# A change to a kernel

A Trainium2 kernel in Tile. Each change is traced through the code before it is run; then its result is given, and at the end why.

## The inputs

From the reference program:

~~~python
D_MODEL = 1024
BATCH = 1
SEQ = 512
DEPTH = 1
CTX_LEN = 256
GRID_W = 64
D_FOURIER = D_MODEL // 2
FOURIER_GROUPS = 4
FOURIER_GROUP_DIM = D_FOURIER // FOURIER_GROUPS
D_REC = D_MODEL - D_FOURIER
REC_HEADS = 4
REC_HEAD_DIM = D_REC // REC_HEADS
CHUNK = 64
SUB_CHUNK = 16
N_EXPERTS = 16
EC_CAPACITY_FACTOR = 2
D_EXPERT = 2816
NORM_EPS = 1e-6
D_IN = D_FOURIER + 5 * D_REC
N_ADA = 6
kernel_name = "hybrid_fnet_hgrn2_ec_moe_dit"
_drawn_inputs = setup_inputs
def setup_inputs(seed: int = 0) -> dict:
    key = jax.random.key(seed)
    ks = jax.random.split(key, 20)
    nrm = lambda k, shape, s: jax.random.normal(k, shape, jnp.float32) * s
    D = D_MODEL
    return {
        "x": nrm(ks[0], (BATCH, SEQ, D), 1.0),
        "c": nrm(ks[1], (BATCH, D), 1.0),
        "ctx": nrm(ks[2], (BATCH, CTX_LEN, D), 1.0),
        "c_ctx": nrm(ks[3], (D,), 1.0),
        "w_ada": nrm(ks[4], (DEPTH, D, N_ADA * D), 0.5 * D ** -0.5),
        "b_ada": nrm(ks[5], (DEPTH, N_ADA * D), 0.01),
        "g_mix": 1.0 + nrm(ks[6], (DEPTH, D), 0.02),
        "w_in": nrm(ks[7], (DEPTH, D, D_IN), D ** -0.5),
        "w_fourier": nrm(ks[8], (DEPTH, FOURIER_GROUPS, FOURIER_GROUP_DIM, FOURIER_GROUP_DIM), FOURIER_GROUP_DIM ** -0.5),
        "lb_logits": nrm(ks[9], (DEPTH + 1, 2, D_REC), 0.5),
        "g_rec": 1.0 + nrm(ks[10], (DEPTH, D_REC), 0.02),
        "w_out": nrm(ks[11], (DEPTH, D, D), D ** -0.5),
        "g_ffn": 1.0 + nrm(ks[12], (DEPTH, D), 0.02),
        "w_router": nrm(ks[13], (DEPTH, D, N_EXPERTS), D ** -0.5),
        "w_exp_gate": nrm(ks[14], (DEPTH, N_EXPERTS, D, D_EXPERT), D ** -0.5),
        "w_exp_up": nrm(ks[15], (DEPTH, N_EXPERTS, D, D_EXPERT), D ** -0.5),
        "w_exp_down": nrm(ks[16], (DEPTH, N_EXPERTS, D_EXPERT, D), D_EXPERT ** -0.5),
        "g_final": 1.0 + nrm(ks[17], (D,), 0.02),
    }
def setup_inputs(seed=0):
    import zlib
    import numpy as np
    out = dict(_drawn_inputs(seed))
    spreads = {}
    factors = {'ctx': 8.0,
     'c_ctx': 8.0,
     'b_ada': 5.599,
     'g_mix': 8.0,
     'lb_logits': 8.0,
     'g_rec': 8.0,
     'g_ffn': 8.0,
     'g_final': 2.871}
    for name, (base, spread) in spreads.items():
        noise = np.random.default_rng([zlib.crc32(name.encode()), seed]).standard_normal(out[name].shape)
        drawn = base * np.exp(spread * noise) if base else spread * noise
        out[name] = __import__('jax').numpy.asarray(drawn.astype(out[name].dtype))
    for name, factor in factors.items():
        out[name] = (out[name] * factor).astype(out[name].dtype)
    return out
~~~

## The kernel

This version passes the check below. Parts that the changes do not touch are left out, as marked.

~~~python
from contextlib import ExitStack
import numpy as np
import concourse.bass as bass
from concourse import mybir
from concourse._compat import with_exitstack
from concourse.masks import make_identity
F32 = mybir.dt.float32
F32R = mybir.dt.float32r
BF16 = mybir.dt.bfloat16
I32 = mybir.dt.int32
AF = mybir.ActivationFunctionType
ALU = mybir.AluOpType
AX = mybir.AxisListType
PSUM = bass.MemoryType.PSUM
P = 128
S = 512
CT = 256
D = 1024
NK = D // P
NH = 4
NE = 16
CAP = 64
DE = 2816
HALF = DE // 2
EPS = 1e-6
NROW = HALF // P
NSLOT_L = 7
NSLOT_R = 4
TURN = 3.0
TURN1 = 1.3
INIT_AT = 4
CTXF = 3
C_COND = 0
C_BADA = 16
C_GMIX = 64
C_GFFN = 72
C_GREC = 80
C_LB = 84
C_WR = 100
C_WF = 228
C_SMALL = 740
K_CC = 0
K_SC = 128
K_MASK = 256
K_IOTA = 448
K_TRI = 512
K_ALL = 640
NPOS = S // 2 + 1
NEV = S // 4 + 1
def raw(ap, offset, dims):
    return bass.AP(ap.tensor, ap.offset + offset, [list(ap.ap[0])] + [list(d) for d in dims])
@with_exitstack
def hybrid_kernel(ctx: ExitStack, tc, x, ctxt, small, const, pos, w_ada, b_ada, w_in, w_out,
                  wg, wu, wd, g_final, out):
    nc = tc.nc
    nv, ns, ng, nt = nc.vector, nc.scalar, nc.gpsimd, nc.tensor
    ALL = slice(None)
    EN = mybir.EngineType
    front = ExitStack()
    ps = ctx.enter_context(tc.tile_pool(name="ps", bufs=1, space=PSUM))
    NB = {"acc": 4, "c": 2, "m": 1, "z": 1}
    def bank(tag, name):
        return ps.tile([P, 512], F32, tag=tag, bufs=NB[tag], name=name)
    pz = ctx.enter_context(tc.tile_pool(name="pz", bufs=1, side="left"))
    pk = tc.alloc_tile_pool(name="pk", bufs=1, side="left")
    p1b = tc.alloc_tile_pool(name="p1b", bufs=1, side="left")
    wst = tc.alloc_tile_pool(name="wst", bufs=1, side="right")
    hl = tc.alloc_tile_pool(name="hl", bufs=1, side="right")
    pc = tc.alloc_tile_pool(name="pc", bufs=1, side="left")
    sm = pz.tile([P, C_SMALL], F32, name="sm")
    ns.dma_start(sm, small)
    cst = pz.tile([P, K_ALL], F32, name="cst")
    ns.dma_start(cst, const)
    ident = pz.tile([P, P], F32, name="ident")
    make_identity(nc, ident)
    ones = pz.tile([P, 8], F32, name="ones")
    ng.memset(ones, 1.0)
    mhalf = pz.tile([P, 8], F32, name="mhalf")
    ng.memset(mhalf, -0.5)
    gt2b = pz.tile([P, 512], F32, name="gt2b")
    mask = cst[:, K_MASK:K_MASK + 192].rearrange("p (l t) -> p l t", l=6).bitcast(I32)
    one = ones[:, 0:1]
    def rms_scale(r_out, ss, n, width):
        nv.tensor_scalar(r_out, ss, 1.0 / width, EPS, op0=ALU.mult, op1=ALU.add)
        ng.tensor_tensor(r_out, r_out, mhalf[:, :n], op=ALU.pow)
    xlat = pk.tile([P, 4, D], F32, tag="rows", name="xlat")
    xctx = p1b.tile([P, 2, D], F32, tag="u", name="xctx")
    RB, SB = 4, 4
    def raw_tile(name):
        return wst.tile([P, 2, 512], F32, tag="raw", bufs=RB, name=name)
    def load_seg(col, kk, name):
        w = raw_tile(name)
        nc.sync.dma_start(w, w_in[kk * 256:(kk + 1) * 256, col:col + 512]
                          .rearrange("(a p) f -> p a f", p=P))
        return w
    def split_tile(w, name, low=None):
        wh = wst.tile([P, 2, 512], F32R, tag="wh", bufs=SB, name=f"{name}h")
        wl = wst.tile([P, 2, 512], F32R, tag="wl", bufs=SB, name=f"{name}l")
        ns.copy(wh, w)
        (low or nv).tensor_tensor(wl, w, wh.bitcast(F32), op=ALU.subtract)
        return wh, wl
    def mm3(o, a, b, start, stop):
        nt.matmul(o, lhsT=a[0], rhs=b[0], start=start, stop=False)
        nt.matmul(o, lhsT=a[1], rhs=b[0], start=False, stop=False)
        nt.matmul(o, lhsT=a[0], rhs=b[1], start=False, stop=stop)
    def pick(pair, sl):
        return (pair[0][sl], pair[1][sl])
    for i in range(4):
        nc.sync.dma_start(xlat[:, i, :], x[i * P:(i + 1) * P])
    cs = pz.tile([P, NK, 32], F32, name="cs")
    ng.memset(cs, 0.0)
    cond = sm[:, C_COND:C_COND + 16].rearrange("p (k r) -> p k r", r=2)
    csig = pz.tile([P, NK, 2], F32, name="csig")
# ... lines 114 to 116 left out
    def ada_mm(acc, k, j, w, n):
        nt.matmul(acc[32 * j:32 * j + 32, :n], lhsT=cs[:, k, :], rhs=w,
                  start=(k == 0), stop=(k == NK - 1), tile_position=(0, 32 * j))
    a1 = pz.tile([P, 2, NK], F32, name="a1")
    sh1 = pz.tile([P, 2, NK], F32, name="sh1")
    def ada_first(hf):
        acc = bank("z", f"adaA{hf}")
        hs = slice(hf * 4, hf * 4 + 4)
        for k in range(NK):
            w = wst.tile([P, 2, 512], F32, tag="wh" if k % 2 else "wl", bufs=SB, name=f"adaw{hf}_{k}")
# ... lines 127 to 130 left out
        row = pc.tile([P, 256], F32, tag="gcc", bufs=2, name=f"adar{hf}")
        nv.tensor_copy(row, acc[:, :256])
        tp = bank("m", f"adaT{hf}")
# ... lines 134 to 141 left out
        t = pc.tile([P, 2, 4], F32, tag="adat", bufs=2, name=f"adat{hf}")
# ... lines 143 to 146 left out
    fq = p1b.tile([P, NH, 3, S], F32, tag="fq", name="xT_")
    xT = fq.rearrange("p h a s -> p (h a s)").rearrange("p (k n) -> p k n", n=S + CT)
    ssq = pz.tile([P, 6], F32, name="ssq")
    rr = pz.tile([P, 6], F32, name="rr")
    def norm_rows(i, rows):
        junk = p1b.tile([P, D], F32, tag="gg", name=f"junk{i}")
        ns.activation(junk, rows, AF.Square, accum_out=ssq[:, i:i + 1])
        rms_scale(rr[:, i:i + 1], ssq[:, i:i + 1], 1, D)
        nv.tensor_scalar(rows, rows, rr[:, i:i + 1], None, op0=ALU.mult)
# ... lines 156 to 158 left out
        tp = bank("acc", f"xTp{k}")
# ... lines 160 to 165 left out
    hlA = hl.tile([P, 2, 4, S], F32R, name="hlA")
    hl2 = tc.alloc_tile_pool(name="hl2", bufs=1, side="right")
    hlB = hl2.tile([P, 2, 4, S], F32R, name="hlB")
    def lat(k, sl=ALL):
        t = hlB if k < 4 else hlA
        return (t[:, 0, k % 4, sl], t[:, 1, k % 4, sl])
    hctx = (pc.tile([P, NK, CT], F32R, name="hctx_h"), pc.tile([P, NK, CT], F32R, name="hctx_l"))
    def modulate(k, r):
        src = xT[:, k, :S] if r == 0 else xT[:, k, S:]
        nv.tensor_scalar(src, src, a1[:, r, k:k + 1], sh1[:, r, k:k + 1], op0=ALU.mult, op1=ALU.add)
        hi, lo = lat(k) if r == 0 else pick(hctx, (ALL, k))
        ns.copy(hi, src)
        nv.tensor_tensor(lo, src, hi.bitcast(F32), op=ALU.subtract)
    lbl = sm[:, C_LB:C_LB + 16].rearrange("p (l q) -> p l q", l=2)
    lb = pz.tile([P, 2, NH], F32, name="lb")
    omlb = pz.tile([P, 2, NH], F32, name="omlb")
    lbt = pz.tile([P, 2, 8], F32, name="lbt")
    lbm = pz.tile([P, 8], F32, name="lbm")
# ... lines 184 to 190 left out
    class Segment:
        def __init__(self, name, col, rows, with_ctx, low=None):
            self.name, self.col, self.rows, self.with_ctx = name, col, rows, with_ctx
            self.al, self.low = None, low
            self.loaded = {}
            self.parts = {}
            self.ahead, self.follow = False, None
        def split(self, kk, a):
            if kk not in self.loaded:
                self.load(kk)
            if a == 0:
                self.parts[kk] = [wst.tile([P, 2, 512], F32R, tag=t, bufs=SB, name=f"{self.name}{kk}{t}")
                                  for t in ("wh", "wl")]
            w, (wh, wl) = self.loaded[kk], self.parts[kk]
            ns.copy(wh[:, a], w[:, a])
            ng.tensor_tensor(wl[:, a], w[:, a], wh[:, a].bitcast(F32), op=ALU.subtract)
        def load(self, kk):
            self.loaded[kk] = load_seg(self.col, kk, f"{self.name}{kk}r")
        def units(self, kk):
# ... lines 210 to 218 left out
            for a in range(2):
# ... lines 220 to 237 left out
                elif self.with_ctx:
                    for i in range(4):
                        cb = slice(i * P, (i + 1) * P)
                        mm3(self.ac[i // 2][:, (i % 2) * CT:(i % 2 + 1) * CT],
                            pick(w, (ALL, cb)), pick(hctx, (ALL, k)),
                            st and i % 2 == 0, sp and i % 2 == 1)
                        if i % 2:
                            yield
        def step(self, kk):
            for _ in self.units(kk):
                pass
    class AdaGroup:
        def __init__(self, g):
            self.g, self.acc = g, None
        def step(self, k):
            g = self.g
            if self.acc is None:
                self.acc = bank("z", f"ada{g}")
            w = (adabuf[0][:, 0:2], adabuf[0][:, 2:4], adabuf[1])[k % 3]
            nc.sync.dma_start(w, w_ada[k * P:(k + 1) * P, g * 2048:(g + 1) * 2048]
                              .rearrange("p (a d) -> p a d", a=2))
            for j in range(4):
                ada_mm(self.acc, k, j, w[:, j // 2, (j % 2) * 512:(j % 2 + 1) * 512], 512)
        def finish(self):
            g = self.g
            brow = pc.tile([P, 512], F32, tag="gcc", bufs=2, name=f"brow{g}")
            ng.memset(brow, 0.0)
            for j in range(4):
                c0 = g * 2048 + j * 512
                ng.dma_start(brow[32 * j:32 * j + 1, :], b_ada[:, c0:c0 + 512])
            row = pc.tile([P, 512], F32, tag="gcc", bufs=2, name=f"adag{g}")
            nv.tensor_tensor(row, self.acc, brow, op=ALU.add)
            tp = bank("m", f"adagT{g}")
            for i in range(4):
                nt.transpose(tp[:, i * P:(i + 1) * P], row[:, i * P:(i + 1) * P], ident)
            return row, raw(tp[:], 0, [[32, 4], [P, 4]])
    sq = Segment("q", 512, False, False)
    sff = Segment("ff", 1536, False, True)
    sfb = Segment("fb", 2048, False, True)
    sv = Segment("v", 1024, True, True)
    sg = Segment("g", 2560, False, False, ng)
    su = Segment("u", 0, False, False, ng)
    ada_first(0)
    sq.load(0)
# ... lines 282 to 297 left out
    for k in range(0, NK, 2):
        tp = bank("c", f"xTc{k}")
        for a in range(2):
            for i in range(2):
                nt.transpose(tp[:, (2 * a + i) * P:(2 * a + i + 1) * P],
                             xctx[:, i, (k + a) * P:(k + a + 1) * P], ident)
        (ns.copy if k % 4 else nv.tensor_copy)(xT[:, k:k + 2, S:],
                                               tp.rearrange("p (a n) -> p a n", a=2))
    for k in range(NK):
        modulate(k, 1)
    fq = p1b.tile([P, NH, 3, S], F32, tag="fq", name="fq")
# ... lines 309 to 311 left out
    v_lat = [p1b.tile([P, 512], F32, name=f"v{i}") for i in range(4)]
    s0 = p1b.tile([P, 2, NH, P], F32, name="s0")
    v_ctx = [pc.tile([P, 512], F32, name=f"vc{i}") for i in range(2)]
    fctx = [pc.tile([P, NH, CT], F32, name=f"fctx{d}") for d in range(2)]
    def gates_ctx(d, seg):
        for b in range(2):
            hs = slice(2 * b, 2 * b + 2)
            ns.activation(fctx[d][:, hs, :], seg.ac[b].rearrange("p (h n) -> p h n", h=2), AF.Sigmoid)
            for i in (2 * b, 2 * b + 1):
                nv.tensor_scalar(fctx[d][:, i, :], fctx[d][:, i, :], omlb[:, d, i:i + 1],
                                 lb[:, d, i:i + 1], op0=ALU.mult, op1=ALU.add)
    def gates_lat(d, seg, i):
        ns.activation(fq[:, i, d, :], seg.al[i], AF.Sigmoid)
        nv.tensor_scalar(fq[:, i, d, :], fq[:, i, d, :], omlb[:, d, i:i + 1], lb[:, d, i:i + 1],
                         op0=ALU.mult, op1=ALU.add)
    zero = pc.tile([P, CT], F32, name="zero")
    ng.memset(zero, 0.0)
    def ctx_states(d):
        gs = []
        for b in range(2):
            g = pc.tile([P, 2, CT], F32, tag="gcc", bufs=2, name=f"gcc{d}_{b}")
            ng.memset(g[:, :, CT - 1:CT] if d == 0 else g[:, :, 0:1], 1.0)
            for a in range(2):
                f = fctx[d][:, 2 * b + a, :]
                o, i_ = (g[:, a, CT - 2::-1], f[:, CT - 1:0:-1]) if d == 0 else (g[:, a, 1:], f[:, :CT - 1])
                nv.tensor_tensor_scan(o, i_, zero[:, :CT - 1], 1.0, ALU.mult, ALU.add)
            nv.scalar_tensor_tensor(g, fctx[d][:, 2 * b:2 * b + 2, :], -1.0, g, op0=ALU.add, op1=ALU.mult)
            gs.append(g)
        yield
        for b in range(2):
            tp = bank("m", f"kcT{d}_{b}")
            for a in range(2):
                for n in range(2):
                    nt.transpose(tp[:, (2 * a + n) * P:(2 * a + n + 1) * P], gs[b][:, a, n * P:(n + 1) * P], ident)
            kt = pc.tile([P, 4, P], F32, tag="kct", name=f"kct{d}_{b}")
            ns.copy(kt.rearrange("p a b -> p (a b)"), tp)
            yield
            so = bank("z", f"s0p{d}_{b}")
            for a in range(2):
                h = 2 * b + a
                for n in range(2):
                    nt.matmul(so[:, a * P:(a + 1) * P], lhsT=kt[:, 2 * a + n, :],
                              rhs=v_ctx[n][:, h * P:(h + 1) * P], start=(n == 0), stop=(n == 1))
            ns.activation(s0[:, d, 2 * b:2 * b + 2, :], so[:, :2 * P].rearrange("p (a e) -> p a e", a=2),
                          AF.Copy, scale=-1.0)
            yield
    adabuf = (pk.tile([P, 4, D], F32, tag="rows", name="adabuf0"),
              p1b.tile([P, 2, D], F32, tag="gg", name="adabuf1"))
# ... lines 360 to 364 left out
    for i in range(4):
        ns.copy(v_lat[i], sv.al[i])
    for i in range(2):
        ns.copy(v_ctx[i], sv.ac[i])
    gt1b = pk.tile([P, D], F32, tag="gt1", name="gt1b")
    arow1, atp = ag1.finish()
    sh2 = pz.tile([P, NK], F32, name="sh2")
# ... lines 372 to 384 left out
    a2 = pz.tile([P, NK], F32, name="a2")
    nv.scalar_tensor_tensor(a2.rearrange("p (j i) -> p j i", j=2), atp[:, 0:2, :], 1.0,
                            sm[:, C_GFFN:C_GFFN + 8].rearrange("p (j i) -> p j i", j=2),
                            op0=ALU.add, op1=ALU.mult)
    for j in range(2):
# ... lines 390 to 392 left out
    cst0 = ctx_states(0)
    next(cst0)
    for kk in range(4):
        for n, _ in enumerate(sfb.units(kk)):
            if kk > 0 and n % 8 == 4:
                next(cst0, None)
    for _ in cst0:
        pass
# ... lines 401 to 405 left out
    class Filler:
        def __init__(self):
            self.q = []
            self.due = []
            self.new = []
        def add(self, name, gen):
            self.q.append((name, gen))
        def post(self, fn):
            self.new.append(fn)
        def flush(self):
            for fn in self.due:
                fn()
            self.due, self.new = self.new, []
        def take(self, n):
            c = 0.0
            while n > 0 and self.q:
                try:
                    c = next(self.q[0][1]) or 0.65
                    self.flush()
                    n -= 1
                except StopIteration:
                    self.q.pop(0)
            if not self.q:
                self.flush()
                self.flush()
            return c
        def until(self, name):
            while any(nm == name for nm, _ in self.q):
                self.take(1)
    sg.ahead = su.ahead = True
    sg.follow = su
    for a in range(2):
        sg.split(0, a)
    gg = p1b.tile([P, NH, S], F32, tag="gg", name="gg")
    front.enter_context(tc.manual_schedule(engines={EN.PE, EN.DVE, EN.Activation, EN.Pool}))
    fill = Filler()
    def gate_out(i):
        ns.activation(gg[:, i, :], sg.al[i], AF.Silu)
    def g_units():
        for kk in range(4):
            for n, _ in enumerate(sg.units(kk)):
                if kk == 3 and n >= 4:
                    fill.post(lambda i=n - 4: gate_out(i))
                yield
    fill.add("g", g_units())
    for _ in ctx_states(1):
        fill.take(CTXF)
    pc.release()
    ph = tc.alloc_tile_pool(name="ph", bufs=1, side="left", reuse_waits="tile")
    mr = pk.tile([P, 2, NH, S], F32R, tag="rows", name="mr")
    mrh = [mr[:, 0, h, :] for h in range(NH)]
    mrl = [mr[:, 1, h, :] for h in range(NH)]
    HEADS = {}
    INIT = {}
    def head_init(h):
        f, q = fq[:, h, 0:2, :], fq[:, h, 2, :]
        X = ph.tile([P, 4, S], F32, tag="X", bufs=2, name=f"X{h}")
        kms = {}
        def merge(B, g):
            if g == 0:
                kms[B] = ph.tile([P, S], F32, tag="km", bufs=2, name=f"km{h}_{B}")
            ns.copy(kms[B].rearrange("p (n g b) -> p n g b", g=2, b=B)[:, :, g, :],
                    X[:, 3 * g, :].rearrange("p (n g b) -> p n g b", g=2, b=B)[:, :, g, :])
        ks = ph.tile([P, S], F32, tag="ks", bufs=1, name=f"ks{h}")
        Ts = [f]
        n = S // 2
        while n >= 4:
            Ts.append(ph.tile([P, 2, n], F32, tag=f"T{S // n}", bufs=1 if n >= S // 8 else 2, name=f"T{h}_{S // n}"))
            n //= 2
        def decay(i):
            v = Ts[i].rearrange("p s (n g) -> p s n g", g=2)
            (ng if i < 3 else nv).tensor_tensor(Ts[i + 1], v[:, :, :, 0], v[:, :, :, 1], op=ALU.mult)
        nv.tensor_tensor(X[:, 1, :], f[:, 1, :], q, op=ALU.mult)
        ns.activation(X[:, 0, :], f[:, 0, :], AF.Identity, bias=one, scale=-1.0)
        decay(0)
        decay(1)
        yield
        nv.tensor_tensor(X[:, 2, :], f[:, 0, :], q, op=ALU.mult)
        ns.activation(X[:, 3, :], f[:, 1, :], AF.Identity, bias=one, scale=-1.0)
        decay(2)
        yield
        merge(1, 0)
        merge(1, 1)
        nv.tensor_tensor(ks, X[:, 0, :], X[:, 3, :], op=ALU.add)
        INIT[h] = (X, ks, kms, merge, Ts, decay)
        yield
    def head_scores(h):
        X, ks, kms, merge, Ts, decay = INIT.pop(h)
        f, q = fq[:, h, 0:2, :], fq[:, h, 2, :]
        at = ph.tile([P, 4, P], F32, tag="at", bufs=2, name=f"at{h}")
        dg = ph.tile([P, 4, 32], F32, tag="dg", bufs=2, name=f"dg{h}")
        def quads(l, kf, qf):
            b = bank("c", f"sc{h}_{l}")
            for c in range(4):
                for qd in range(4):
                    t0 = c * P + qd * 32
                    nt.matmul(b[32 * qd:32 * qd + 32, 32 * c:32 * c + 32],
                              lhsT=kf(t0), rhs=qf(t0), start=True, stop=True,
                              tile_position=(0, 32 * qd))
            return b[:, :P].rearrange("p (c t) -> p c t", c=4)
        def take_scores(l, sc):
            if l == 1:
                ns.copy(dg, sc)
            else:
                nv.copy_predicated(dg, mask[:, l][:, None, :].to_broadcast([P, 4, 32]), sc)
        B = 1
        l = 1
        while B < P:
            if B <= 16:
                nb = 16 // B
                km = kms.pop(B)
                sc = quads(l, lambda t0: km[:, t0:t0 + 32],
                           lambda t0: raw(X[:], S + t0, [[2 * B, nb], [S + B, 2], [1, B]]))
                sc0 = quads(0, lambda t0: ks[:, t0:t0 + 32], lambda t0: q[:, t0:t0 + 32]) if B == 1 else None
            else:
                sc = bank("c", f"sc{h}_b{B}")
                nq = P // B
                for c in range(4):
                    for qd in range(nq):
# ... lines 525 to 527 left out
                        nt.matmul(sc[B * qd:B * qd + B, B * c:B * c + B],
                                  lhsT=X[:, ksl, t0:t0 + B], rhs=X[:, qsl, tq:tq + B],
                                  start=True, stop=True, tile_position=(0, B * qd))
            n = S // (2 * B)
            XA = X[:, 0:2, :].rearrange("p s (n g b) -> p s n g b", g=2, b=B)[:, :, :, 0, :]
            XB = X[:, 2:4, :].rearrange("p s (n g b) -> p s n g b", g=2, b=B)[:, :, :, 1, :]
# ... lines 534 to 542 left out
            if B <= 16:
# ... lines 544 to 546 left out
                if B == 16:
                    for qd in range(4):
                        qs = slice(32 * qd, 32 * qd + 32)
                        ns.copy(at[qs, :, 32 * qd:32 * qd + 32], dg[qs])
            else:
                for qd in range(nq):
                    qs = slice(B * qd, B * qd + B)
                    o = B * (qd ^ 1)
                    ns.copy(at[qs, :, o:o + B], sc[qs, :4 * B].rearrange("p (c t) -> p c t", c=4))
            B *= 2
            l += 1
            yield
        HEADS[h] = (X, Ts[7], at)
    def head_out(h):
        X, T, at = HEADS.pop(h)
        hc = slice(h * P, (h + 1) * P)
        st = ph.tile([P, 2, 3, P], F32, tag="st", name=f"st{h}")
        order = ((0, 1, 2), (3, 2, 1))
        kts = []
        for d in range(2):
            tp = bank("mz"[d], f"ktp{h}_{d}")
            for i, c in enumerate(order[d]):
                nt.transpose(tp[:, i * P:(i + 1) * P], X[:, 3 * d, c * P:(c + 1) * P], ident)
            kt = ph.tile([P, 3, P], F32, tag="kt", bufs=2, name=f"kt{h}_{d}")
            ns.copy(kt.rearrange("p a b -> p (a b)"), tp[:, :384])
            kts.append(kt)
        PE[0] += 0.65
        yield
        for d in range(2):
            dp = bank("mz"[d], f"dS{h}_{d}")
            for i, c in enumerate(order[d]):
                nt.matmul(dp[:, i * P:(i + 1) * P], lhsT=kts[d][:, i, :], rhs=v_lat[c][:, hc],
                          start=True, stop=True)
            for i, c in enumerate(order[d]):
                prev = s0[:, d, h, :] if i == 0 else st[:, d, i - 1, :]
                nv.scalar_tensor_tensor(st[:, d, i, :], prev, T[:, d, c:c + 1],
                                        dp[:, i * P:(i + 1) * P], op0=ALU.mult, op1=ALU.add)
        PE[0] += 1.3
        yield
        op = bank("z", f"o{h}")
        for c in range(4):
            oc = op[:, c * P:(c + 1) * P]
            tk = slice(c * P, (c + 1) * P)
            sf = s0[:, 0, h, :] if c == 0 else st[:, 0, c - 1, :]
            sb = s0[:, 1, h, :] if c == 3 else st[:, 1, 2 - c, :]
            nt.matmul(oc, lhsT=at[:, c, :], rhs=v_lat[c][:, hc], start=True, stop=False)
            nt.matmul(oc, lhsT=X[:, 2, tk], rhs=sf, start=False, stop=False)
            nt.matmul(oc, lhsT=X[:, 1, tk], rhs=sb, start=False, stop=True)
            if c % 2:
                if c == 3:
                    TAILS.append(head_tail(h, op))
                PE[0] += 1.3
                yield
    TAILS = []
    def head_tail(h, op):
        y = ph.tile([P, 4, P], F32, tag="y", name=f"y{h}")
        ss = ph.tile([P, 4], F32, tag="oss", name=f"oss{h}")
        rh = ph.tile([P, 4], F32, tag="orr", name=f"orr{h}")
        yield
        for c in range(4):
            ns.activation(y[:, c, :], op[:, c * P:(c + 1) * P], AF.Square, accum_out=ss[:, c:c + 1])
        rms_scale(rh, ss, 4, P)
        yield
        for c in range(4):
            ns.activation(y[:, c, :], op[:, c * P:(c + 1) * P], AF.Copy, scale=rh[:, c:c + 1])
        yield
        yt = op
        for c in range(4):
            nt.transpose(yt[:, c * P:(c + 1) * P], y[:, c, :], ident)
        PE[0] += 0.43
        yield
        tmp = ph.tile([P, S], F32, tag="ytmp", name=f"ytmp{h}")
        nv.scalar_tensor_tensor(tmp, yt, sm[:, C_GREC + h:C_GREC + h + 1], gg[:, h, :],
                                op0=ALU.mult, op1=ALU.mult)
        ns.copy(mrh[h], tmp)
        (nv if h == NH - 1 else ng).tensor_tensor(mrl[h], tmp, mrh[h].bitcast(F32), op=ALU.subtract)
        yield
    raws, wos = {}, {}
    def load_out(k):
        raws[k] = raw_tile(f"wo{k}r")
        nc.sync.dma_start(raws[k].rearrange("p a f -> p (a f)"), w_out[k * P:(k + 1) * P, :])
    def gate_cols(k, a, eng):
        eng.tensor_tensor(raws[k][:, a], raws[k][:, a], gt1b[:, a * 512:(a + 1) * 512], op=ALU.mult)
    def split_high(k, a):
        if a == 0:
            wos[k] = [wst.tile([P, 2, 512], F32R, tag=t, bufs=SB, name=f"wo{k}{t}") for t in ("wh", "wl")]
        ns.copy(wos[k][0][:, a], raws[k][:, a])
    def split_low(k, a, eng):
        wh, wl = wos[k]
        eng.tensor_tensor(wl[:, a], raws[k][:, a], wh[:, a].bitcast(F32), op=ALU.subtract)
    mf = hlA
    mix = [(mf[:, 0, g, :], mf[:, 1, g, :]) for g in range(4)] + [(mrh[h], mrl[h]) for h in range(NH)]
    oacc = {}
    def out_mm(i, k, hf):
        mm3(oacc[i][hf], pick(mix[k], (ALL, slice(i * P, (i + 1) * P))), pick(wos[k], (ALL, hf)),
            k == 0, k == NK - 1)
    FT = {}
    H = S // 2
    def after_u():
        u_sb = p1b.tile([P, NH, S], F32, tag="u", name="u_sb")
        def wo_step(k, n):
            if n in (0, 2):
                gate_cols(k, n // 2, ng)
            elif n in (3, 5):
                split_high(k, n // 4)
            elif n in (4, 6):
                split_low(k, n // 6, ng)
        for kk in range(4):
            for n, _ in enumerate(su.units(kk)):
                if kk == 3 and n >= 4:
                    fill.post(lambda i=n - 4: ns.copy(u_sb[:, i, :], su.al[i]))
                if kk == 2 and n == 0:
                    hl2.release()
                    FT["pt"] = pt = tc.alloc_tile_pool(name="pt", bufs=1, side="right", reuse_waits="tile")
                    ptab = pt.tile([P, 2, 2, NPOS], F32, name="ptab")
                    nc.sync.dma_start(ptab, pos.rearrange("p (a b n) -> p a b n", a=2, b=2))
                if n == 0:
                    load_out(kk)
                if kk > 0:
                    fill.post(lambda k=kk - 1, n=n: wo_step(k, n))
                yield 0.65
        ab = pt.tile([P, 2, 512], F32, name="ab")
        folds, fts, rs, o = {}, {}, {}, {}
        def prep(a):
            pb = bank("acc", f"abp{a}")
            nt.matmul(pb, lhsT=cst[:, K_CC + a * P:K_CC + (a + 1) * P], rhs=sm[:, C_WF:C_WF + 512],
                      start=True, stop=True)
            fill.post(lambda: ns.copy(ab[:, a, :], pb))
        def fold(g, eng):
            u = u_sb[:, g, :]
            fe = pt.tile([P, H], F32, tag="fe", bufs=2, name=f"fe{g}")
            be = pt.tile([P, 2], F32, tag="be", bufs=4, name=f"be{g}")
            ng.memset(fe[:, 0:1], 0.0)
            eng.tensor_tensor(fe[:, 1:], u[:, 1:H], u[:, S - 1:H:-1], op=ALU.add)
            eng.tensor_tensor(u[:, S - 1:H:-1], u[:, 1:H], u[:, S - 1:H:-1], op=ALU.subtract)
            eng.tensor_tensor(be[:, 0:1], u[:, 0:1], u[:, H:H + 1], op=ALU.add)
            eng.tensor_tensor(be[:, 1:2], u[:, 0:1], u[:, H:H + 1], op=ALU.subtract)
            folds[g] = fe, be
        def turned(g):
            fe, u = folds[g][0], u_sb[:, g, :]
            tp = bank("acc", f"fdT{g}")
            for a, src in enumerate((fe[:, :P], fe[:, P:], u[:, H:H + P], u[:, H + P:])):
                nt.transpose(tp[:, a * P:(a + 1) * P], src, ident)
            fts[g] = pt.tile([P, 4, P], F32, tag="fdt", bufs=2, name=f"fdt{g}")
            fill.post(lambda: ns.copy(fts[g].rearrange("p a b -> p (a b)"), tp))
        def positions(g):
            ft, be = fts[g], folds[g][1]
            rs[g] = r = pt.tile([P, 2, NPOS], F32, tag="pq", bufs=2, name=f"pq{g}")
            pps = []
            for a in range(2):
                pp = bank("acc", f"fp{g}_{a}")
                for m in range(2):
                    nt.matmul(pp[:, :NPOS], lhsT=ft[:, 2 * a + m, :], rhs=ptab[:, a, m, :],
                              start=(m == 0), stop=(m == 1))
                pps.append(pp)
            def evict():
                ns.activation(r[:, 0, :NEV], pps[0][:, :NEV], AF.Identity, bias=be[:, 0:1])
                ns.activation(r[:, 0, NEV:], pps[0][:, NEV:NPOS], AF.Identity, bias=be[:, 1:2])
                ns.copy(r[:, 1, :], pps[1][:, :NPOS])
            fill.post(evict)
        def channels(g):
            o[g] = []
            for a in (1, 0):
                pp = bank("acc", f"fo{g}_{a}")
                nt.matmul(pp[:, :NPOS], lhsT=ab[:, a, g * P:(g + 1) * P], rhs=rs[g][:, a, :],
                          start=True, stop=True)
                o[g].append(pp)
            fill.post(lambda: ns.copy(rs[g][:, 1, :], o[g][0][:, :NPOS]))
            fill.post(lambda: out_rows(g))
        def out_rows(g):
            oc, bs = o[g][1], rs[g][:, 1, :]
            tmp = fts[g].rearrange("p a b -> p (a b)")
            nv.tensor_tensor(tmp[:, 0:H + 1:2], oc[:, :NEV], bs[:, :NEV], op=ALU.subtract)
            nv.tensor_tensor(tmp[:, 1:H:2], oc[:, NEV:NPOS], bs[:, NEV:NPOS], op=ALU.subtract)
            nv.tensor_tensor(tmp[:, S - 2:H:-2], oc[:, 1:NEV - 1], bs[:, 1:NEV - 1], op=ALU.add)
            nv.tensor_tensor(tmp[:, S - 1:H:-2], oc[:, NEV:NPOS], bs[:, NEV:NPOS], op=ALU.add)
        def out_split(g, low):
            tmp = fts[g].rearrange("p a b -> p (a b)")
            if low:
                ng.tensor_tensor(mf[:, 1, g, :], tmp, mf[:, 0, g, :].bitcast(F32), op=ALU.subtract)
            else:
                ns.copy(mf[:, 0, g, :], tmp)
        def out(i, k):
            for hf in range(2):
                out_mm(i, k, hf)
                yield 0.65
        prep(0)
        fill.post(lambda: fold(0, nv))
        yield 0.43
        prep(1)
        fill.post(lambda: fold(1, ng))
        yield -0.43
        for g in (0, 2):
            turned(g)
            fill.post(lambda: wo_step(3, 0))
            yield 0.43
            turned(g + 1)
            fill.post(lambda: wo_step(3, 2))
            yield -0.43
            positions(g)
            if g == 0:
                fill.post(lambda: fold(2, nv))
                fill.post(lambda: wo_step(3, 3))
                fill.post(lambda: wo_step(3, 5))
            yield -1.7
            positions(g + 1)
            if g == 0:
                fill.post(lambda: fold(3, ng))
                fill.post(lambda: wo_step(3, 4))
            yield -1.7
            channels(g)
            if g == 0:
                fill.post(lambda: wo_step(3, 6))
            yield -0.85
            channels(g + 1)
            fill.post(lambda: out_split(g, False))
            yield 0.85
            yield 0
            fill.post(lambda: out_split(g, True))
            fill.post(lambda: out_split(g + 1, False))
            yield 0
            fill.post(lambda: out_split(g + 1, True))
            yield -0.1
        for i in range(2):
            oacc[i] = [bank("acc", f"op{i}_{hf}") for hf in range(2)]
        for k in range(4):
            for i in range(2):
                yield from out(i, k)
    fill.add("u", after_u())
    def all_scores():
        for h in range(NH):
            yield from head_scores(h)
            OUTS.append(head_out(h))
    OUTS, INITS = [], []
    def step_outs():
        for lst in (OUTS, TAILS, INITS):
            for g in list(lst):
                if next(g, g) is g:
                    lst.remove(g)
    PE = [0.0]
    def fill_to(t):
        while PE[0] < t and fill.q:
            c = fill.take(1)
            PE[0] += abs(c)
            if c < 0:
                break
    for _ in head_init(0):
        fill.take(1)
    for n, _ in enumerate(all_scores()):
        PE[0] += 1.1 if n % 7 == 2 else 0.55
        if n % 7 == INIT_AT and n < 21:
            INITS.append(head_init(n // 7 + 1))
        step_outs()
        fill.flush()
        fill_to(TURN)
        PE[0] = max(0.0, PE[0] - TURN)
    oacc[2] = [bank("c", f"op2_{hf}") for hf in range(2)]
    while OUTS or TAILS:
        step_outs()
        fill_to(TURN1)
        PE[0] = max(0.0, PE[0] - TURN1)
    fill.until("u")
    front.close()
    front.enter_context(tc.manual_schedule(engines={EN.PE}))
    pt = FT["pt"]
    pt.release()
    ph.release()
    p1b.release()
    px = tc.alloc_tile_pool(name="px", bufs=1, side="left", reuse_waits="tile")
    acc_x = px.tile([P, 4, D], F32, name="acc_x")
    wl_pool = tc.alloc_tile_pool(name="wl", bufs=1, side="left", reuse_waits="tile")
    nc.sync.dma_start(acc_x, x.rearrange("(i p) d -> p i d", p=P))
    for k in range(4, NK):
        load_out(k)
        for a in range(2):
            gate_cols(k, a, ng)
    oacc[3] = [bank("z", "op3_0"), bank("m", "op3_1")]
    for i in (2, 3):
        for k in range(4):
            for hf in range(2):
                out_mm(i, k, hf)
            if i == 3:
                for a in range(2):
                    split_high(4 + k, a)
                    split_low(4 + k, a, nv)
    wr = sm[:, C_WR:C_WR + 128].rearrange("p (k e) -> p k e", e=NE)
    w2 = pz.tile([P, NK, NE], F32, name="w2")
    nv.tensor_tensor(w2, wr, a2[:, :, None].to_broadcast([P, NK, NE]), op=ALU.mult)
    aff = pz.tile([P, 4, NE], F32, name="aff")
    posm = pz.tile([P, 4, NE], F32, name="posm")
    rr2 = pz.tile([P, 4], F32, name="rr2")
    ss2 = pz.tile([P, 4], F32, name="ss2")
    mx = pz.tile([P, 4], F32, name="mx")
    sme = pz.tile([P, 4], F32, name="sme")
    b16 = pz.tile([P, NE], F32, name="b16")
    tri = pz.tile([P, 2, P], BF16, name="tri")
    nv.tensor_copy(tri[:, 0, :], cst[:, K_TRI:K_TRI + P])
    ng.memset(tri[:, 1, :], 1.0)
    pq = tc.alloc_tile_pool(name="pq", bufs=1, side="right")
    sh2r = pq.tile([P, NK, P], F32, tag="x2t", bufs=2, name="sh2r")
    ng.tensor_copy(sh2r, sh2[:, :, None].to_broadcast([P, NK, P]))
    cand = [pq.tile([NE, (CAP if i else 0) + P], F32, name=f"cand{i}") for i in range(4)]
    junk2 = pq.tile([P, D], F32, name="junk2")
    ssh = pq.tile([P, 4, 2], F32, name="ssh")
    x2ts = {}
    def finish(i, hf):
        for k in range(4, NK, 2):
            for kk in (k, k + 1):
                out_mm(i, kk, hf)
            if k + 2 < NK:
                yield
        hs = slice(hf * 512, (hf + 1) * 512)
        nv.tensor_tensor(acc_x[:, i, hs], oacc[i][hf], acc_x[:, i, hs], op=ALU.add)
        ns.activation(junk2[:, hs], acc_x[:, i, hs], AF.Square, accum_out=ssh[:, i, hf:hf + 1])
        yield
    def turn_rows(i, hf):
        if hf == 0:
            x2ts[i] = pq.tile([P, NK, P], F32, tag="x2t", bufs=2, name=f"x2t{i}")
        tp = bank("acc" if i < 3 else "c", f"x2tp{i}_{hf}")
        for a in range(4):
            k = 4 * hf + a
            nt.transpose(tp[:, a * P:(a + 1) * P], acc_x[:, i, k * P:(k + 1) * P], ident)
        (nv.tensor_copy if hf and i == 3 else ns.copy)(x2ts[i][:, 4 * hf:4 * hf + 4].rearrange("p a n -> p (a n)"), tp)
    def scale(i):
        r = rr2[:, i:i + 1]
        nv.tensor_scalar(r, ssh[:, i, 0:1], ssh[:, i, 1:2], 1.0 / D, op0=ALU.add, op1=ALU.mult)
        nv.tensor_scalar(r, r, EPS, None, op0=ALU.add)
        ng.tensor_tensor(r, r, mhalf[:, :1], op=ALU.pow)
    def logits(i):
        lp = bank("acc", f"lp{i}")
        for k in range(NK):
            nt.matmul(lp[:, :NE], lhsT=x2ts[i][:, k, :], rhs=w2[:, k, :], start=(k == 0), stop=(k == NK - 1))
        af = aff[:, i, :]
        nv.scalar_tensor_tensor(af, lp[:, :NE], rr2[:, i:i + 1], b16, op0=ALU.mult, op1=ALU.add)
        nv.tensor_reduce(mx[:, i:i + 1], af, axis=AX.X, op=ALU.max, negate=True)
        ns.activation(af, af, AF.Exp, bias=mx[:, i:i + 1], accum_out=sme[:, i:i + 1])
        nv.reciprocal(sme[:, i:i + 1], sme[:, i:i + 1])
        nv.tensor_scalar(af, af, sme[:, i:i + 1], None, op0=ALU.mult)
    def aff_rows(i):
        tp = bank("acc", f"affT{i}")
        nt.transpose(tp[:NE, :P], aff[:, i, :], ident)
        nv.tensor_copy(cand[i][:, CAP if i else 0:], tp[:NE, :P])
    m8 = pq.tile([NE, CAP // 8, 8], F32, name="m8")
    def top(n):
        for r in range(CAP // 8):
            o = cand[n + 1][:, 8 * r:8 * r + 8] if n < 3 else m8[:, r]
            nv.max(o, cand[n])
            if n < 3 or r < CAP // 8 - 1:
                nv.match_replace(cand[n], o, cand[n], -1.0)
    def router_shift():
        bp = bank("acc", "b16p")
        for k in range(NK):
            nt.matmul(bp[:, :NE], lhsT=sh2r[:, k, :], rhs=wr[:, k, :], start=(k == 0), stop=(k == NK - 1))
        ns.copy(b16, bp[:, :NE])
    later = {3: [router_shift]}
    for i in range(4):
        n = 4 * i
        for at_, act in ((n + 2, lambda i=i: turn_rows(i, 0)), (n + 4, lambda i=i: turn_rows(i, 1)),
                         (n + 5, lambda i=i: logits(i)), (n + 7, lambda i=i: aff_rows(i))):
            later.setdefault(at_, []).append(act)
    done = 0
    for i in range(4):
        for hf in range(2):
            for _ in finish(i, hf):
                if done == 4 * i + 3:
                    scale(i)
                for act in later.pop(done, ()):
                    act()
# ... lines 915 to 921 left out
    xn = pk.tile([P, 4, D], F32, tag="rows", name="xn")
    for i in range(4):
        for hf in range(2):
            hs = slice(hf * 512, (hf + 1) * 512)
            ns.activation(xn[:, i, hs], acc_x[:, i, hs], AF.Copy, scale=rr2[:, i:i + 1])
    top(3)
    tp = bank("m", "leastT")
    nt.transpose(tp[:, :NE], m8[:, CAP // 8 - 1, 7:8].to_broadcast([NE, P]), ident[:NE, :NE])
    least = tp[:, None, :NE].to_broadcast([P, 4, NE])
    ge = pq.tile([P, 4, NE], F32, name="ge")
    tied = pq.tile([P, 4, 2, NE], BF16, name="tied")
    nv.tensor_tensor(tied[:, :, 0], aff, least, op=ALU.is_gt)
    nv.tensor_tensor(tied[:, :, 1], aff, least, op=ALU.is_equal)
    nv.tensor_tensor(ge, aff, least, op=ALU.is_ge)
# ... lines 936 to 941 left out
    need = pq.tile([P, NE], F32, name="need")
    tie = pq.tile([P, 4, NE], F32, name="tie")
# ... lines 944 to 948 left out
    nv.tensor_tensor(tie, tie, needb, op=ALU.is_le)
    nv.tensor_tensor(posm, posm, ge, op=ALU.mult)
    nv.tensor_tensor(posm, posm, tie, op=ALU.mult)
# ... lines 952 to 954 left out
    pe = tc.alloc_tile_pool(name="pe", bufs=1, side="right", reuse_waits="tile")
    iota = cst[:, K_IOTA:K_IOTA + CAP]
    gfin = pk.tile([P, D], F32, tag="gt1", name="gfin")
    nslot = NSLOT_L + NSLOT_R
    cnt = [0]
    def slot(name):
        i = cnt[0] % nslot
        cnt[0] += 1
        return (wl_pool if i < NSLOT_L else pe).tile([P, DE], F32, tag=f"w{i}", name=name)
    def load_slot(src, name):
        t = slot(name)
        nc.sync.dma_start(t, src)
        return t
    CH = ((0, 512), (512, 512), (1024, 384))
    def gather(xst, oh, e, k):
        if e == 0:
            gather.gp, o = bank("c", f"gp{e}_{k}"), 0
        else:
            if k % 4 == 0:
                gather.gp = bank("m", f"gp{e}_{k}")
            o = (k % 4) * P
        for i in range(4):
            nt.matmul(gather.gp[:, o:o + P], lhsT=xn[:, i, k * P:(k + 1) * P],
                      rhs=oh[:, i].rearrange("p a j -> p (a j)"), start=(i == 0), stop=(i == 3))
        ns.activation(xst[:, k].rearrange("p a j -> p (a j)"), gather.gp[:, o:o + P], AF.Identity,
                      bias=sh2[:, k:k + 1], scale=a2[:, k:k + 1])
    xst = None
    for e in range(NE):
        fresh = e % 2 == 0
        if fresh:
            oh = pe.tile([P, 4, 2, CAP], F32, tag="oh", name=f"oh{e}")
# ... lines 986 to 988 left out
            xst = pe.tile([P, NK, 2, CAP], F32, tag="xst", bufs=2, name=f"xst{e}")
# ... lines 990 to 992 left out
        def up(w, name, first=False):
# ... lines 994 to 996 left out
            for k in range(NK):
                if first and k + 1 < NK:
                    gather(xst, oh, e, k + 1)
                t = load_slot(w[e, k * P:(k + 1) * P, :], f"{name}w{e}_{k}")
                for i, (c0, n) in enumerate(CH):
                    for hf in range(2):
                        nt.matmul(b[i][64 * hf:64 * hf + 64, :n], lhsT=xst[:, k, e % 2, :],
# ... lines 1004 to 1006 left out
        hid = pe.tile([P, HALF], F32, tag="hid", name=f"hid{e}")
        gb = up(wg, "g", e == 0)
        if e == 0:
            front.close()
            ns.dma_start(gfin, g_final.partition_broadcast(P))
        for i, (c0, n) in enumerate(CH):
            ns.activation(hid[:, c0:c0 + n], gb[i][:, :n], AF.Silu)
        ohg = pe.tile([P, 4, 2, CAP], F32, tag="ohg", name=f"ohg{e}")
        for i in range(4):
# ... lines 1016 to 1018 left out
        tp = bank("m", f"ohT{e}")
        for i in range(4):
            nt.transpose(tp[:, i * P:(i + 1) * P], ohg[:, i].rearrange("p a j -> p (a j)"), ident)
        oht = pe.tile([P, S], F32, tag="oht", bufs=2, name=f"oht{e}")
# ... lines 1023 to 1026 left out
        hidT = pe.tile([P, NROW, P], F32, tag="hidT", name=f"hidT{e}")
# ... lines 1028 to 1053 left out
        ye = pe.tile([P, 512], F32, tag="ye", name=f"ye{e}")
        nv.tensor_tensor(ye, db, gt2b, op=ALU.mult)
# ... lines 1056 to 1063 left out
    gt2f = pe.tile([P, D], F32, tag="xst", bufs=2, name="gt2f")
# ... lines 1065 to 1068 left out
    ssf = pe.tile([P, 4, 5], F32, name="ssf")
    rf = pe.tile([P, 4], F32, name="rf")
    junkf = pe.tile([P, HALF], F32, tag="hid", name="junkf")
    wdq = wd[NE - 1].rearrange("(h p r) d -> p h r d", h=2, p=P)
    BLOCKS = ((0, 256), (256, 256), (512, 256), (768, 128), (896, 128))
# ... lines 1074 to 1089 left out
    def combine_last(n, db):
# ... lines 1091 to 1093 left out
        ye = pe.tile([P, 256], F32, tag="ye", name=f"yq{n}")
# ... lines 1095 to 1128 left out
        for _ in part:
# ... lines 1130 to 1140 left out
    ph = 2.0 * np.pi * ((m * n) % S) / S
# ... lines 1142 to 1161 left out
def kernel(**inputs):
# ... lines 1163 to 1187 left out
    for name, v in ins.items():
        v = np.ascontiguousarray(v)
        arrays[f"in_{name}_dram"] = v
        args.append(nc.dram_tensor(f"in_{name}_dram", v.shape, mybir.dt.from_np(v.dtype),
                                   kind="ExternalInput").ap())
    args.append(nc.dram_tensor("out_0_dram", (S, D), F32, kind="ExternalOutput").ap())
# ... lines 1194 to 1198 left out
~~~

## The check

Each version is built for the chip and then run in the instruction-level simulator with its race detector on. The run must end, and the outputs must be finite and agree with the reference within bounds. A version can fail by a data race, a semaphore race, a deadlock, NaN or inf, wrong values, a read of memory that it has not written, or a refusal by the build. The simulator fills memory that was never written with NaN and refuses most reads of bytes that still belong to an earlier tile. Tile gives a tile its slot at its first write; tiles of one tag take their slots in the order in which the code first writes them, while other ready work may be reordered; a deadlock over slots is found when the kernel is built.

## Change 1, to the kernel above

~~~diff
--- before.py
+++ after.py
@@ -439,6 +439,8 @@
     gg = p1b.tile([P, NH, S], F32, tag="gg", name="gg")
     front.enter_context(tc.manual_schedule(engines={EN.PE, EN.DVE, EN.Activation, EN.Pool}))
     fill = Filler()
+    early = pz.tile([P, 1], F32, name="early")
+    ns.activation(early, one, AF.Silu)
     def gate_out(i):
         ns.activation(gg[:, i, :], sg.al[i], AF.Silu)
     def g_units():
@@ -563,24 +565,30 @@
         st = ph.tile([P, 2, 3, P], F32, tag="st", name=f"st{h}")
         order = ((0, 1, 2), (3, 2, 1))
         kts = []
-        for d in range(2):
+        def turn_keys(d):
             tp = bank("mz"[d], f"ktp{h}_{d}")
             for i, c in enumerate(order[d]):
                 nt.transpose(tp[:, i * P:(i + 1) * P], X[:, 3 * d, c * P:(c + 1) * P], ident)
             kt = ph.tile([P, 3, P], F32, tag="kt", bufs=2, name=f"kt{h}_{d}")
-            ns.copy(kt.rearrange("p a b -> p (a b)"), tp[:, :384])
             kts.append(kt)
-        PE[0] += 0.65
-        yield
-        for d in range(2):
+            fill.post(lambda: ns.copy(kt.rearrange("p a b -> p (a b)"), tp[:, :384]))
+        def states(d):
             dp = bank("mz"[d], f"dS{h}_{d}")
             for i, c in enumerate(order[d]):
                 nt.matmul(dp[:, i * P:(i + 1) * P], lhsT=kts[d][:, i, :], rhs=v_lat[c][:, hc],
                           start=True, stop=True)
-            for i, c in enumerate(order[d]):
-                prev = s0[:, d, h, :] if i == 0 else st[:, d, i - 1, :]
-                nv.scalar_tensor_tensor(st[:, d, i, :], prev, T[:, d, c:c + 1],
-                                        dp[:, i * P:(i + 1) * P], op0=ALU.mult, op1=ALU.add)
+            def update():
+                for i, c in enumerate(order[d]):
+                    prev = s0[:, d, h, :] if i == 0 else st[:, d, i - 1, :]
+                    nv.scalar_tensor_tensor(st[:, d, i, :], prev, T[:, d, c:c + 1],
+                                            dp[:, i * P:(i + 1) * P], op0=ALU.mult, op1=ALU.add)
+            fill.post(update)
+        for d in range(2):
+            turn_keys(d)
+        PE[0] += 0.65
+        yield
+        for d in range(2):
+            states(d)
         PE[0] += 1.3
         yield
         op = bank("z", f"o{h}")
@@ -592,33 +600,35 @@
             nt.matmul(oc, lhsT=at[:, c, :], rhs=v_lat[c][:, hc], start=True, stop=False)
             nt.matmul(oc, lhsT=X[:, 2, tk], rhs=sf, start=False, stop=False)
             nt.matmul(oc, lhsT=X[:, 1, tk], rhs=sb, start=False, stop=True)
-            if c % 2:
-                if c == 3:
-                    TAILS.append(head_tail(h, op))
+            if c == 1:
                 PE[0] += 1.3
                 yield
-    TAILS = []
-    def head_tail(h, op):
         y = ph.tile([P, 4, P], F32, tag="y", name=f"y{h}")
         ss = ph.tile([P, 4], F32, tag="oss", name=f"oss{h}")
         rh = ph.tile([P, 4], F32, tag="orr", name=f"orr{h}")
+        tmp = ph.tile([P, S], F32, tag="ytmp", name=f"ytmp{h}")
+        def squares():
+            for c in range(4):
+                ns.activation(y[:, c, :], op[:, c * P:(c + 1) * P], AF.Square, accum_out=ss[:, c:c + 1])
+        def scaled():
+            for c in range(4):
+                ns.activation(y[:, c, :], op[:, c * P:(c + 1) * P], AF.Copy, scale=rh[:, c:c + 1])
+        def gated():
+            nv.scalar_tensor_tensor(tmp, op, sm[:, C_GREC + h:C_GREC + h + 1], gg[:, h, :],
+                                    op0=ALU.mult, op1=ALU.mult)
+        fill.post(squares)
+        PE[0] += 1.3
+        yield
+        rms_scale(rh, ss, 4, P)
+        fill.post(scaled)
         yield
         for c in range(4):
-            ns.activation(y[:, c, :], op[:, c * P:(c + 1) * P], AF.Square, accum_out=ss[:, c:c + 1])
-        rms_scale(rh, ss, 4, P)
-        yield
-        for c in range(4):
-            ns.activation(y[:, c, :], op[:, c * P:(c + 1) * P], AF.Copy, scale=rh[:, c:c + 1])
-        yield
-        yt = op
-        for c in range(4):
-            nt.transpose(yt[:, c * P:(c + 1) * P], y[:, c, :], ident)
+            nt.transpose(op[:, c * P:(c + 1) * P], y[:, c, :], ident)
+        fill.post(gated)
         PE[0] += 0.43
         yield
-        tmp = ph.tile([P, S], F32, tag="ytmp", name=f"ytmp{h}")
-        nv.scalar_tensor_tensor(tmp, yt, sm[:, C_GREC + h:C_GREC + h + 1], gg[:, h, :],
-                                op0=ALU.mult, op1=ALU.mult)
-        ns.copy(mrh[h], tmp)
+        fill.post(lambda: ns.copy(mrh[h], tmp))
+        yield
         (nv if h == NH - 1 else ng).tensor_tensor(mrl[h], tmp, mrh[h].bitcast(F32), op=ALU.subtract)
         yield
     raws, wos = {}, {}
@@ -646,7 +656,7 @@
         u_sb = p1b.tile([P, NH, S], F32, tag="u", name="u_sb")
         def wo_step(k, n):
             if n in (0, 2):
-                gate_cols(k, n // 2, ng)
+                gate_cols(k, n // 2, nv)
             elif n in (3, 5):
                 split_high(k, n // 4)
             elif n in (4, 6):
@@ -775,11 +785,17 @@
     fill.add("u", after_u())
     def all_scores():
         for h in range(NH):
-            yield from head_scores(h)
+            scores = head_scores(h)
+            while True:
+                for _ in range(2):
+                    fill.flush()
+                if next(scores, 0) == 0:
+                    break
+                yield
             OUTS.append(head_out(h))
     OUTS, INITS = [], []
     def step_outs():
-        for lst in (OUTS, TAILS, INITS):
+        for lst in (OUTS, INITS):
             for g in list(lst):
                 if next(g, g) is g:
                     lst.remove(g)
@@ -797,15 +813,20 @@
         if n % 7 == INIT_AT and n < 21:
             INITS.append(head_init(n // 7 + 1))
         step_outs()
-        fill.flush()
         fill_to(TURN)
         PE[0] = max(0.0, PE[0] - TURN)
     oacc[2] = [bank("c", f"op2_{hf}") for hf in range(2)]
-    while OUTS or TAILS:
+    while OUTS:
+        for _ in range(2):
+            fill.flush()
         step_outs()
         fill_to(TURN1)
         PE[0] = max(0.0, PE[0] - TURN1)
     fill.until("u")
+    for k in range(4, NK):
+        load_out(k)
+        for a in range(2):
+            gate_cols(k, a, ng)
     front.close()
     front.enter_context(tc.manual_schedule(engines={EN.PE}))
     pt = FT["pt"]
@@ -816,10 +837,6 @@
     acc_x = px.tile([P, 4, D], F32, name="acc_x")
     wl_pool = tc.alloc_tile_pool(name="wl", bufs=1, side="left", reuse_waits="tile")
     nc.sync.dma_start(acc_x, x.rearrange("(i p) d -> p i d", p=P))
-    for k in range(4, NK):
-        load_out(k)
-        for a in range(2):
-            gate_cols(k, a, ng)
     oacc[3] = [bank("z", "op3_0"), bank("m", "op3_1")]
     for i in (2, 3):
         for k in range(4):
~~~

### Trace

1. Hunks in order.
 - `early`: new [P,1] fp32 tile in `pz`, written by one ScalarE Silu.
 - `head_out`, first half: the copies into `kt` and the updates of `st` become posted closures; banks "m" and "z", tags "kt" and "st".
 - `head_out`, second half: absorbs `head_tail`; squares, scaling, gating and the `mrh` copy are posted; tags "y", "oss", "orr", "ytmp", bank "z".
 - `wo_step`: `gate_cols` moves from GpSimd to VectorE; tag "raw".
 - `all_scores`: two flushes before each `next(scores, 0)`.
 - `step_outs`: drops `TAILS`.
 - Main loop: loses its single flush; the `while OUTS` loop gains two.
 - `load_out`/`gate_cols` for k = 4..7 move before `front.close()`.

2. `early`. It reads `one = ones[:, 0:1]`, filled by `ng.memset(ones, 1.0)` near the top. An SBUF to SBUF activation is legal, and nothing reads the result.
 Space in the mixing phase, from printed tiles:
 - `pz`, with `early`'s 32 bytes: about 11424.
 - `pk`: 20480. `p1b`: 53248. `ph`: 42496.
 - `wst`: 49152. `hl`: 16384. `pt`: 18656.
 - Sum: 211840.
 The Trainium skill's SBUF page gives about 208 KiB usable, so about 1,000 bytes remain. Left-out lines might hold more tiles, but the growth is only one 32-byte slot; `ytmp`, `y` and `kt` keep their sizes.

3. The flush rule. `flush` runs `due`, then sets `due = new`, so a posted closure runs on the second flush. The question for each posted write is whether two flushes come before the code that reads it is traced; otherwise the reader would be recorded ahead of its writer.
 In the main loop the order is two flushes, `next(scores)`, `step_outs()`, `fill_to`. A closure posted in `step_outs` at trip n has run before `step_outs` at trip n+1, whether or not `take` flushed in between.

4. Generator end test: `next(scores, 0) == 0`. `head_scores` yields None, and `None == 0` is False, so only exhaustion breaks. B runs 1,2,4,…,64: seven yields per head, 28 trips, so `n % 7` keeps its meaning. `HEADS[h]` is set on the resume after the seventh yield, before `OUTS.append(head_out(h))`.

5. Head 0 by hand. `head_out(0)` is appended on the resume that gives n = 7.
 - n=7: transposes into ktp0_0 (bank m) and ktp0_1 (bank z); two copies posted.
 - n=8: the flushes have emitted the copies by now, then `states(0)` and `states(1)` read `kts[d]`. Both banks' old tiles have had their readers traced before dS is written.
 - n=9: the updates are emitted by now (st written, dp read), then op's matmuls for c=0,1 read `st[:, 0, 0]`, `st[:, 1, 2]` and `st[:, 1, 1]`.
 - n=10: c=2,3; squares posted.
 - n=11: squares emitted by now, `rms_scale(rh, ss, 4, P)` reads a written `ss`; `scaled` posted.
 - n=12: `scaled` emitted by now, four transposes read y and overwrite op; `gated` posted.
 - n=13: `gated` emitted by now; the `mrh` copy posted.
 - n=14: that copy emitted by now, then `mrl` is computed.
 Every reader follows its writer.

6. Do closures capture the wrong variable? `turn_keys(d)` has its own `tp` and `kt`; `states(d)` has its own `dp` and `d`; `h`, `op`, `y`, `tmp` belong to one generator frame. No loop variable escapes.

7. Overlap of heads at n=14. `OUTS` holds heads 0 and 1, head 0 first. Head 1's `turn_keys(1)` takes bank z; op0's last reader, `gated`, was traced by n=13. `ytmp` (one buffer) is last read at n=14 and next written at n=20. `y`, `oss`, `orr` and `st` have similar gaps.
 X has two buffers: `head_init(2)` writes at n=11, while X0's last matmul is at n=10. T's last reader is the update, emitted by n=9. No slot wait points to an instruction traced later.

8. Do the shifted flushes upset `after_u`? Late binding matters in `fill.post(lambda: out_split(g + 1, True))`: run after g becomes 2, it would look up `fts[3]`. That post is followed by `yield -0.1`; `take` moves it to `due`, and the negative cost breaks `fill_to`. The next trip's two flushes, in either loop, run it with g still 0. At three to four takes a trip, the g=0 pass falls well inside the 28 trips. For g=2 the variable no longer changes.
 Elsewhere an earlier flush only advances a FIFO list: `split_high` precedes `split_low`, the `rs` copy precedes `out_rows`, and `out_rows(g+1)` precedes `out_split`.

9. `gate_cols` on VectorE. Operands are fp32 SBUF tiles starting at partition 0, so no cross-quadrant pair arises. `load_out(k)` is traced at kk=k, n=0; the step is posted one kk later, and for k=3 after the last kk. VectorE may wait on that DMA, whose slot waits on older splits by ScalarE and GpSimd. For a cycle those splits would need a VectorE instruction traced after `gate_cols`; none appears. Parts of `units` are left out, so its exact split points are unseen, but wo tiles and su tiles together need at most four "wh" slots at once (wos0, wos1, su2, su3, with su2's matmuls traced before wos2).

10. `gg` in `gated`, first emitted by n=13. The g segment has 32 units; 18 are taken before the main loop and three to four each trip after, so `gate_out(3)` is traced around trip 5. `gated` has one PSUM input, op; gg is in SBUF.

11. Drain. Head 3 is appended when `all_scores` ends. Each `while OUTS` trip flushes twice before `step_outs`, so steps 1 to 8 repeat step 5, and head 2's `mrl` is traced in the first trip. The last action, `mrl` on VectorE, is direct, so nothing stays posted. When the queue empties, `take` flushes twice as well.

12. Moved loads. After `fill.until("u")` all `split_low(0..3)` are traced, so four "raw" slots become free. `gt1b` is still live, since `gfin` comes later. GpSimd order is fixed here, but `gate_cols` waits only on its DMA, and that only on earlier reads. `split_high(4 + k, a)` still follows. `wst` lies outside the released `pt`, `ph` and `p1b`.

13. Weighing. No place yields a reader ahead of its writer, a cyclic slot wait or an illegal operand. The riskiest new access is `states(d)` reading `kts[d]` after its posted copy; the line that closes it is `for _ in range(2): fill.flush()` ahead of `next(scores, 0)`, repeated in `while OUTS`. The arithmetic is unchanged. The remaining doubt lies in the unseen lines of `units` and `head_scores`. The forecast is that the version passes.

Verdict before the run: it passes the check (chance of passing: 89 in 100).

### Result

The version passed the check.

## Why change 1 passed

A near version deadlocked:

~~~text
DeadlockException: Deadlock detected!
Tile gfin_3430 (needed by I-3551, InstDMACopy from kernel.py::1019) is waiting for a slot of tag 'gt1' of pool 'pk' (bufs=1); all of that tag's slots are held by gt1b_759.
Tile ktp1_1_2211 (needed by I-2212, InstMatmult from kernel.py::571) is waiting for a slot of tag 'z' of pool 'ps' (bufs=1); all of that tag's slots are held by o0_1964.
Tile wo7r_2951 (needed by I-2952, InstDMACopy from kernel.py::630) is waiting for a slot of tag 'raw' of pool 'wst' (bufs=4); all of that tag's slots are held by wo3r_2108, wo4r_2939, wo5r_2943, wo6r_2947.
[cut]
~~~

From that version to this one (the hunks that bear on the fault; 2 others are left out):

~~~diff
--- before.py
+++ after.py
@@ -595,32 +601,33 @@
             nt.matmul(oc, lhsT=X[:, 2, tk], rhs=sf, start=False, stop=False)
             nt.matmul(oc, lhsT=X[:, 1, tk], rhs=sb, start=False, stop=True)
-            if c % 2:
-                if c == 3:
-                    TAILS.append(head_tail(h, op))
+            if c == 1:
                 PE[0] += 1.3
                 yield
-    TAILS = []
-    def head_tail(h, op):
         y = ph.tile([P, 4, P], F32, tag="y", name=f"y{h}")
         ss = ph.tile([P, 4], F32, tag="oss", name=f"oss{h}")
         rh = ph.tile([P, 4], F32, tag="orr", name=f"orr{h}")
+        tmp = ph.tile([P, S], F32, tag="ytmp", name=f"ytmp{h}")
+        def squares():
+            for c in range(4):
+                ns.activation(y[:, c, :], op[:, c * P:(c + 1) * P], AF.Square, accum_out=ss[:, c:c + 1])
+        def scaled():
+            for c in range(4):
+                ns.activation(y[:, c, :], op[:, c * P:(c + 1) * P], AF.Copy, scale=rh[:, c:c + 1])
+        def gated():
+            nv.scalar_tensor_tensor(tmp, op, sm[:, C_GREC + h:C_GREC + h + 1], gg[:, h, :],
+                                    op0=ALU.mult, op1=ALU.mult)
+        fill.post(squares)
+        PE[0] += 1.3
+        yield
+        rms_scale(rh, ss, 4, P)
+        fill.post(scaled)
         yield
         for c in range(4):
-            ns.activation(y[:, c, :], op[:, c * P:(c + 1) * P], AF.Square, accum_out=ss[:, c:c + 1])
-        yield
-        rms_scale(rh, ss, 4, P)
-        yield
-        for c in range(4):
-            ns.activation(y[:, c, :], op[:, c * P:(c + 1) * P], AF.Copy, scale=rh[:, c:c + 1])
-        yield
-        yt = op
-        for c in range(4):
-            nt.transpose(yt[:, c * P:(c + 1) * P], y[:, c, :], ident)
+            nt.transpose(op[:, c * P:(c + 1) * P], y[:, c, :], ident)
+        fill.post(gated)
         PE[0] += 0.43
         yield
-        tmp = ph.tile([P, S], F32, tag="ytmp", name=f"ytmp{h}")
-        nv.scalar_tensor_tensor(tmp, yt, sm[:, C_GREC + h:C_GREC + h + 1], gg[:, h, :],
-                                op0=ALU.mult, op1=ALU.mult)
-        ns.copy(mrh[h], tmp)
+        fill.post(lambda: ns.copy(mrh[h], tmp))
+        yield
         (nv if h == NH - 1 else ng).tensor_tensor(mrl[h], tmp, mrh[h].bitcast(F32), op=ALU.subtract)
         yield
@@ -789,5 +796,5 @@
     OUTS, INITS = [], []
     def step_outs():
-        for lst in (OUTS, TAILS, INITS):
+        for lst in (OUTS, INITS):
             for g in list(lst):
                 if next(g, g) is g:
~~~

The riskiest place is PSUM tag "z", which has one bank: `NB = {"acc": 4, "c": 2, "m": 1, "z": 1}`. Head 1's second key turn writes `ktp1_1` there, and must follow the last use of `o0` on the in-order PE stream fixed by `manual_schedule`.

In the near version the tail is a separate generator with an idle first `yield`, and the squares and `rms_scale` are separated by another `yield`. Head 0's matmuls end at n=10; squares come at 11, `rms_scale` at 12, the scaled copies at 13, transposes at 14. Head 1 is appended at n=14, and `for lst in (OUTS, TAILS, INITS)` steps it first. So `ktp1_1`'s transposes precede those of `o0` on PE, yet wait for `o0`. The message prints that pair: `ktp1_1_2211` waits for 'z', held by `o0_1964`. The waits of `gfin` and `wo7r` are likely consequences.

The passing version continues in `head_out` without the idle step: `fill.post(squares)` at n=10, transposes at n=12, `gated` emitted by n=13. Everything touching `o0` is traced before n=14. The one-bank rule comes from the code, the slot wait from the message.

The base kernel's tail was saved by keeping squares and `rms_scale` in one step: transposes at n=13. Its gating `scalar_tensor_tensor`, traced at n=14 after `ktp1_1`, runs on VectorE and needs no later PE work, so `ktp1_1` can wait for it without a cycle.

On a chip. No chip run of this version is shown, and a pass in the simulator leaves that open.

The trace in hindsight. The forecast was right. Step 7 decided it: `op0`'s last reader by n=13, `ktp1_1` at n=14. Step 13 named another access as riskiest, though the near run shows the "z" turnover is where the order broke.

Two counts are off. Step 8, "three to four takes a trip": at n=8, PE gains 0.55+1.3=1.85, leaving at most two takes of 0.65 under 3.0; at n=9 it gains 2.4, leaving at most one. Step 10, "around trip 5": takes of 4, 4, 3 and 3 finish the 14 remaining units at n=3, given eight units per `kk`. Neither changes the outcome.

Step 9 rested on left-out lines of `units`; the pass settles its slot doubt, and step 2's space doubt, for the build.

To carry over. When a staged generator under a manual schedule gains or loses a `yield`, recount whether every PE access to its single-buffered PSUM bank is still traced before the next head's first write to that bank, including the order in which the lists are stepped.
